# A change to a kernel

A Trainium2 kernel in Tile. Each change is traced through the code before it is run; then its result is given, and at the end why.

## The inputs

From the reference program:

~~~python
D_MODEL = 1024
BATCH = 1
SEQ = 1024
DEPTH = 2
GRID_W = 64
CTX_LEN = 256
N_BRANCH = 4
BRANCH_W = 256
EPS = 1e-6
ROPE_BASE = 10000.0
BLOCK = 128
NEG_INF = -1e30
POOL_WINDOWS = (2, 4, 8, 16)
POOL_GROUP = BRANCH_W // len(POOL_WINDOWS)
MLA_HEADS = 4
MLA_NOPE = 64
MLA_ROPE = 32
MLA_V = 64
MLA_Q_RANK = 192
MLA_KV_RANK = 128
DIFF_HEADS = 4
DIFF_QK = 32
DIFF_V = 2 * DIFF_QK
SWA_HEADS = 4
SWA_KV_HEADS = 2
SWA_HEAD = 64
SWA_WINDOW = 128
SPLITS = (
    ('pool_in', BRANCH_W),
    ('mla_cq', MLA_Q_RANK),
    ('mla_ckv', MLA_KV_RANK),
    ('mla_kr', MLA_ROPE),
    ('diff_q', DIFF_HEADS * 2 * DIFF_QK),
    ('diff_k', DIFF_HEADS * 2 * DIFF_QK),
    ('diff_v', DIFF_HEADS * DIFF_V),
    ('swa_q', SWA_HEADS * SWA_HEAD),
    ('swa_k', SWA_KV_HEADS * SWA_HEAD),
    ('swa_v', SWA_KV_HEADS * SWA_HEAD),
    ('gates', N_BRANCH * BRANCH_W),
    ('merge', N_BRANCH * D_MODEL),
)
IN_COLS = sum(w for _, w in SPLITS)
_drawn_inputs = setup_inputs
def setup_inputs(seed: int = 0) -> dict:
    key = jax.random.key(seed)
    ks = jax.random.split(key, 24)
    L = DEPTH
    def nrm(k, shape, s):
        return jax.random.normal(k, shape, jnp.float32) * s
    return {
        'x': nrm(ks[0], (BATCH, SEQ, D_MODEL), 1.0),
        'c': nrm(ks[1], (BATCH, D_MODEL), 1.0),
        'ctx': nrm(ks[2], (BATCH, CTX_LEN, D_MODEL), 1.0),
        'c_ctx': nrm(ks[3], (D_MODEL,), 1.0),
        'w_mod': nrm(ks[4], (L, D_MODEL, 3 * D_MODEL), 0.5 * D_MODEL ** -0.5),
        'b_mod': nrm(ks[5], (L, 3 * D_MODEL), 0.01),
        'g_pre': 1.0 + nrm(ks[6], (L, D_MODEL), 0.05),
        'g_post': 1.0 + nrm(ks[7], (L, D_MODEL), 0.05),
        'w_in': nrm(ks[8], (L, D_MODEL, IN_COLS), D_MODEL ** -0.5),
        'w_pool': nrm(ks[9], (L, len(POOL_WINDOWS), POOL_GROUP, POOL_GROUP), POOL_GROUP ** -0.5),
        's_pool': 1.0 + nrm(ks[10], (L, BRANCH_W), 0.05),
        'g_cq': 1.0 + nrm(ks[11], (L, MLA_Q_RANK), 0.05),
        'w_uq': nrm(ks[12], (L, MLA_Q_RANK, MLA_HEADS * (MLA_NOPE + MLA_ROPE)), MLA_Q_RANK ** -0.5),
        'g_ckv': 1.0 + nrm(ks[13], (L, MLA_KV_RANK), 0.05),
        'w_uk': nrm(ks[14], (L, MLA_KV_RANK, MLA_HEADS * MLA_NOPE), MLA_KV_RANK ** -0.5),
        'w_uv': nrm(ks[15], (L, MLA_KV_RANK, MLA_HEADS * MLA_V), MLA_KV_RANK ** -0.5),
        'lam_q1': nrm(ks[16], (L, DIFF_QK), 0.1),
        'lam_k1': nrm(ks[17], (L, DIFF_QK), 0.1),
        'lam_q2': nrm(ks[18], (L, DIFF_QK), 0.1),
        'lam_k2': nrm(ks[19], (L, DIFF_QK), 0.1),
        'g_diff': 1.0 + nrm(ks[20], (L, DIFF_V), 0.05),
        'sink': nrm(ks[21], (L, SWA_HEADS), 0.5),
        'w_br': nrm(ks[22], (L, N_BRANCH, BRANCH_W, D_MODEL), BRANCH_W ** -0.5),
        'w_out': nrm(ks[23], (L, D_MODEL, D_MODEL), D_MODEL ** -0.5),
    }
def setup_inputs(seed=0):
    import zlib
    import numpy as np
    out = dict(_drawn_inputs(seed))
    spreads = {}
    factors = {'b_mod': 3.038,
     'g_post': 2.801,
     's_pool': 3.756,
     'g_cq': 8.0,
     'g_ckv': 8.0,
     'lam_q1': 4.642,
     'lam_q2': 5.247,
     'lam_k2': 5.109,
     'g_diff': 4.497,
     'sink': 64.0}
    for name, (base, spread) in spreads.items():
        noise = np.random.default_rng([zlib.crc32(name.encode()), seed]).standard_normal(out[name].shape)
        drawn = base * np.exp(spread * noise) if base else spread * noise
        out[name] = __import__('jax').numpy.asarray(drawn.astype(out[name].dtype))
    for name, factor in factors.items():
        out[name] = (out[name] * factor).astype(out[name].dtype)
    return out
~~~

## The kernel

This version passes the check below. Parts that the changes do not touch are left out, as marked.

~~~python
import math
from contextlib import ExitStack
import concourse.bass as bass
import concourse.tile as tile
from concourse import mybir
from concourse._compat import with_exitstack
F = mybir.dt.float32
R = mybir.dt.float32r
AF = mybir.ActivationFunctionType
ALU = mybir.AluOpType
AX = mybir.AxisListType
DRAM = bass.MemoryType.DRAM
# ... lines 13 to 21 left out
ALL = [(0, 512), (512, 512), (1024, 256)]
LAT = [(0, 512), (512, 512)]
W_CKV, W_CQ0, W_DQ, W_DK, W_DV, W_SQ, W_SK, W_SV, W_POOL, W_G, W_M, W_X, W_O = 0, 1, 2, 4, 6, 8, 10, 11, 12, 14, 22, 54, 55
WT = 128 * 8 * 128
@with_exitstack
def kernel_body(ctx: ExitStack, tc: tile.TileContext, A: dict, out: bass.AP):
# ... lines 28 to 124 left out
    class Later:
# ... lines 126 to 128 left out
        def add(self, gen, delay):
            self.gens.append([gen, self.now + delay])
        def tick(self, us):
            self.now += us
            while self.gens and self.gens[0][1] <= self.now:
                g = self.gens[0]
                d = next(g[0], None)
                if d is None:
                    self.gens.pop(0)
# ... lines 138 to 141 left out
        def drain(self):
            while self.gens:
                self.tick(1.0)
# ... lines 145 to 149 left out
    class RowMods:
# ... lines 151 to 158 left out
        def load(self, n):
# ... lines 160 to 172 left out
        def step(self):
# ... lines 174 to 178 left out
            self.load(self.at)
            self.load(self.at + 1)
            w = self.w.pop(self.at)
# ... lines 182 to 188 left out
    def col_rs(acc, n, p):
        nt = n // 128
        pc = ps_o.tile([128, 512], F, name="acc", tag="acc")[:, 0:nt]
        for i in range(nt):
            nc.tensor.matmul(pc[:, i:i + 1], acc[:, i * 128:(i + 1) * 128], ones[:, 0:1], start=True, stop=True)
        rs = p.tile([128, 4], F, name="crs", tag="crs")[:, 0:nt]
        ts(rs, pc, 1.0 / D, EPS, ALU.mult, ALU.add)
        tt(rs, rs, nhalf[:, 0:nt], ALU.pow, nc.gpsimd)
        return rs
    def square_ones(p):
        o = p.tile([128, 128], F, name="sq1", bufs=1)
        nc.gpsimd.memset(o, 1.0)
        return o
    def spread(rs, n, p, sq1):
        nt = n // 128
        dg = p.tile([128, 4, 128], F, name="dg", tag="dg", bufs=1)
        for i in range(nt):
            ts(dg[:, i], ident, rs[:, i:i + 1])
        rb = ps_t.tile([128, 4, 128], F, name="pt", tag="pt").rearrange("p a b -> p (a b)")
        for i in range(nt):
            nc.tensor.matmul(rb[:, i * 128:(i + 1) * 128], sq1, dg[:, i], start=True, stop=True)
        return rb[:, 0:n]
    def sum_sq(acc, x, k, p, e=None):
        if k == 0:
            act(acc, x, AF.Square)
        else:
            q = p.tile([128, 512], F, name="sq", tag="sq", bufs=3)[:, 0:x.shape[-1]]
            act(q, x, AF.Square)
            tt(acc, acc, q, ALU.add, e)
    class Stream:
        def __init__(self):
            self.p = pool("ws", 2)
            self.cur = {}
        def load(self, key, tiles=None, e=nc.gpsimd, use=None):
            l, i = key
            if use is not None:
                key = key + (use,)
            if key in self.cur:
                return
            m = 96 if i == W_X else 128
            raw = self.p.tile([128, KT, 128], F, name="wraw", tag="wraw")[:, :, 0:m]
            if i >= W_O:
                src = A["w_out"][l, i - W_O]
            else:
                off = l * (54 * WT + 128 * 8 * 96) + i * WT
                src = A["w_in"][off:off + 128 * 8 * m].rearrange("(p k c) -> p k c", p=128, k=KT)
            dma(raw, src)
            wh, wl = tiles or [self.p.tile([128, KT, 128], R, name=n, tag=n) for n in ("wh", "wl")]
            split(raw, wh[:, :, 0:m], wl[:, :, 0:m], e)
            self.cur[key] = (wh, wl, m)
        def group(self, key, ps, c0, n, ks, xh=None, xl=None):
            wh, wl, m = self.cur[key]
            mm3(ps, lambda k: wh[:, k, 0:m], lambda k: wl[:, k, 0:m],
                xh or (lambda k: H(0, k, c0, n)), xl or (lambda k: H(1, k, c0, n)), ks, KT)
        def body(self, key, chunks, evac, keep=False, pre=None):
            m = self.cur[key][2]
            for c0, n in chunks:
                if pre:
                    pre(c0, n)
                ps = dense_ps(n, m)
                for k in range(KT):
                    self.group(key, ps, c0, n, [k])
                    if k == KT - 1:
                        evac(ps, c0, n)
                    yield 3 * n / 512 * 0.216
            if not keep:
                del self.cur[key]
    class Dense:
        def __init__(self, l):
            self.l = l
            self.items = []
            self.gen = None
            self.owed = 0.0
            self.ticks = []
        def add(self, name, load, body):
            self.items.append((name, load, body))
        def tile(self, st, i, chunks, evac, pre=None):
            self.add(i, lambda: st.load((self.l, i)), lambda: st.body((self.l, i), chunks, evac, pre=pre))
        def step(self):
            while True:
# ... lines 269 to 275 stand in the diff
                    nxt = [it for it in self.items if it[1]]
                    if nxt:
                        nxt[0][1]()
                try:
                    c = next(self.gen)
                    for t in self.ticks:
                        t.tick(c)
                    return c
                except StopIteration:
                    self.gen = None
        def fill(self, us):
            self.owed += us
            while self.owed > 0:
                c = self.step()
                if c is None:
                    self.owed = 0
                    return
                self.owed -= c
        def until(self, name):
            while any(it[0] == name for it in self.items):
                self.step()
            while self.gen is not None:
                try:
                    next(self.gen)
                except StopIteration:
                    self.gen = None
            self.owed = 0.0
    def startup(es, three, crow):
        p = pool("su", 2, es, side="right")
        sq1 = square_ones(p)
        m0 = mods[0]
        sums = p.tile([128, KT, 2], F, name="sums", bufs=1)
        x0 = h_tile(0, 1, F)
        x1a, x1b = (h_tile(a, 2, F).rearrange("p k n -> p (k n)").rearrange("p (k n) -> p k n", k=4) for a in range(2))
        jk = p.tile([128, D], F, name="jk", bufs=1)
        tiles = [p.tile([128, KT, 128], R, name=f"w2{i}", bufs=1) for i in range(2)]
        x2 = p.tile([128, KT, 256], F, name="x2", bufs=1)
        h_tile(0, 0)
        h_tile(1, 0)
        def X(k, c0):
            return x0[:, k] if c0 == 0 else x2[:, k] if c0 == SEQ else (x1a, x1b)[k // 4][:, k % 4]
        def fetch(c0, n, ks=range(0, KT, 2)):
            for k in ks:
                x = x0 if c0 == 0 else x2 if c0 == SEQ else (x1a, x1b)[k // 4]
                j = k % 4 if c0 == 512 else k
                dma(x[:, j:j + 2], A["xt"][k:k + 2, :, c0:c0 + n].rearrange("k p n -> p k n"))
        rbs = {}
        def scaled(c0, n, e=None):
            acc = p.tile([128, 512], F, name="nacc", tag="nacc")[:, 0:n]
            for k in range(KT):
                sum_sq(acc, X(k, c0), k, p, e)
            yield
            rs = col_rs(acc, n, p)
            yield
            rbs[c0] = spread(rs, n, p, sq1)
            yield
        def finish(k, c0, n):
            c = 0 if c0 < SEQ else 1
            x, hi, lo = X(k, c0), H(0, k, c0, n), H(1, k, c0, n)
            a, b = m0.ab[:, 1, k, c:c + 1], m0.ab[:, 0, k, c:c + 1]
            if c0:
                stt(x, x, a, rbs[c0], ALU.mult, ALU.mult)
                act(hi, x, AF.Identity, bias=b)
                stt(lo, x, b, hi.bitcast(F), ALU.add, ALU.subtract)
            else:
                act(x, x, AF.Identity, scale=a, bias=b)
                split(x, hi, lo)
        mw, wm = {}, {}
        def mod_load(k):
            if k < KT:
                mw[k] = p.tile([128, KT, 128], F, name="wmod", tag="wmod", bufs=3)
                dma(mw[k], A["w_mods"][k])
                wm[k] = p.tile([128, D], F, name="wmr", tag="wmr", bufs=WMB)
                dma(wm[k], A["w_modt"][0, 8 + k])
        rows = {}
        def mod_rows(k):
            if k < KT:
                w = mw.pop(k)
                ps = dense_ps(512)
                for i in range(KT):
# ... lines 356 to 359 left out
        def mod_run(k):
            if k < KT:
                r, ps = rows.pop(k)
# ... lines 363 to 369 left out
        st.load((0, three[0]), None, nc.vector)
        mod_load(0)
        st.load((0, three[1]), None, nc.vector)
        mod_load(1)
        st.load((0, three[2]), tiles, nc.vector)
# ... lines 375 to 429 left out
    def layer(l, es_prev):
# ... lines 431 to 433 left out
        dense = Dense(l)
# ... lines 435 to 478 left out
        with ExitStack() as es:
# ... lines 480 to 486 left out
            for c in ALL[1 if l == 0 else 0:]:
                if l:
                    later.upto(lambda: c[0] in ready)
                for i in three:
                    if i != W_CQ0 or c in qch:
                        for us in st.body((l, i), [c], z_of(i), True):
# ... lines 493 to 498 left out
            if es_prev:
                later.drain()
# ... lines 501 to 529 left out
        def roped(w, dst, chunks, scale, heads, hd, tabs):
            keep = {}
            def ev1(ps, c0, n):
                if c0 == 0:
                    vals.drain()
                    keep[0] = p2.tile([128, T], F, name="zt1", tag="zt1", bufs=1)
                act(keep[0][:, c0:c0 + n], ps, scale=scale)
            dense.tile(st, w, chunks, ev1)
# ... lines 538 to 553 left out
            dense.tile(st, w + 1, chunks, ev2, pre)
        def values(w, dst, h0):
            keep = {}
            def ev(ps, c0, n):
                if c0 == 0:
                    vals.drain()
                    keep[0] = p2.tile([128, T], F, name="zt1", tag="zt1", bufs=1)
                act(keep[0][:, c0:c0 + n], ps)
                if (c0, n) == ALL[-1]:
                    vals.add(tr(), 2.0)
            dense.tile(st, w, ALL, ev)
# ... lines 565 to 577 left out
                    yield 1.6
        def keys_swa():
            keep = {}
            def pre(c0, n):
                keep["t"] = table("C64k", c0, n), table("Ss", c0, n)
            def ev(ps, c0, n):
                z = f32("zc", n)
                act(z, ps)
                vals.add(rest(z, swap(z, n), keep["t"], c0, n), 2.0)
            def rest(z, zs, tabs, c0, n):
                tt(z, z, tabs[0], ALU.mult)
                tt(zs, zs, tabs[1], ALU.mult, nc.gpsimd)
                tt(z, z, zs, ALU.add)
                spl(z, *(lambda h, a=a: dma(heads_inner(skd[a, :, :, c0:c0 + n]), h) for a in range(2)))
                yield 0.1
            dense.tile(st, W_SK, ALL, ev, pre)
        def gates(j):
            def ev(ps, c0, n):
                z = f32("zc", n)
                act(z, ps)
                dma(zgd[j, :, c0:c0 + n], z)
            dense.tile(st, W_G + j, qch, ev)
        def pooled():
            LP = 8 + SEQ + 8 + CTX + 8
            H_, L_ = slice(64, 128), slice(0, 64)
            wph = p2.tile([128, 2, 128], R, name="wph", bufs=1)
            wpl = p2.tile([128, 2, 128], R, name="wpl", bufs=1)
            spc = p2.tile([128, 2], F, name="spc", bufs=1)
            keep = {}
            def pos(c0):
                return c0 + 8 if c0 < SEQ else c0 + 16
            def weights():
                wpr = f32("zc", 256).rearrange("p (a b) -> p a b", a=2)
                nc.gpsimd.memset(wpr, 0.0)
                for g in range(4):
                    o = 64 * (g % 2)
                    dma(wpr[o:o + 64, g // 2, o:o + 64], A["w_pool"][l, g])
                split(wpr, wph, wpl)
                dma(spc, A["s_pool"][l].rearrange("(j p) -> p j", p=128))
            for j in range(2):
                def ev(ps, c0, n, j=j):
                    if c0 == 0:
                        vals.drain()
                        if j == 0:
                            weights()
                        keep[j] = p2.tile([128, LP], F, name="up", tag="zt1", bufs=1)
                        nc.gpsimd.memset(keep[j], 0.0)
                    act(keep[j][:, pos(c0):pos(c0) + n], ps)
                dense.tile(st, W_POOL + j, qch, ev)
                def rest(j=j):
                    for c0, n in qch:
                        up = keep[j][:, pos(c0) - 8:pos(c0) + n + 8]
                        w = n + 16
                        a = f32("t1", w)
                        b = f32("t2", w)
                        tt(a[:, 1:w], up[:, 0:w - 1], up[:, 1:w], ALU.add)
                        if j == 0:
                            tt(b[H_, 8:8 + n], a[H_, 7:7 + n], a[H_, 9:9 + n], ALU.add)
                        else:
                            tt(b[:, 2:w - 1], a[:, 1:w - 2], a[:, 3:w], ALU.add)
                            tt(a[:, 4:w - 3], b[:, 2:w - 5], b[:, 6:w - 1], ALU.add)
                            tt(b[H_, 8:8 + n], a[H_, 4:4 + n], a[H_, 12:12 + n], ALU.add)
                        nc.vector.tensor_copy(out=b[L_, 8:8 + n], in_=a[L_, 8:8 + n])
                        rc = f32("tab_C", n)
                        dma(rc, A["rcnt"][j, :, c0:c0 + n])
                        t1 = f32("tab_S", n)
                        tt(t1, b[:, 8:8 + n], rc, ALU.mult)
                        tt(t1, t1, up[:, 8:8 + n], ALU.subtract)
                        hl_ = {}
                        spl(t1, lambda h: hl_.__setitem__(0, h), lambda h: hl_.__setitem__(1, h))
                        ps = dense_ps(n)
                        mm3(ps, lambda k: wph[:, j], lambda k: wpl[:, j], lambda k: hl_[0], lambda k: hl_[1], [0], 1)
                        yv = f32("zc", n)
                        act(yv, ps, scale=spc[:, j:j + 1])
                        dma(yd[0][j, :, c0:c0 + n], yv)
                        yield 0.65 * n / 512
                dense.add(f"pool{j}", None, rest)
        vals, ups = Later(), Later()
        dense.ticks = [ahead_, vals, ups]
        values(W_DV, dvd, 0)
# ... lines 658 to 671 stand in the diff
            dma(t[0:n], A[name][l, n0:n0 + n].unsqueeze(1))
            return t[0:n]
        def wsplit(name, r0, rows, cols):
            raw = f32("zc", cols)[0:rows]
            dma(raw, A[name][l, r0:r0 + rows])
            h = p1b.tile([128, cols], R, name=f"{name}{r0}h")[0:rows]
            lo = p1b.tile([128, cols], R, name=f"{name}{r0}l")[0:rows]
            split(raw, h, lo)
            return h, lo
        gkv = gcol("g_ckv", 0, 128)
        gq0 = gcol("g_cq", 0, 128)
        gq1 = gcol("g_cq", 128, 64)
        wq0 = wsplit("w_uq", 0, 128, 384)
        wq1 = wsplit("w_uq", 128, 64, 384)
        wuk = wsplit("w_uk", 0, 128, 256)
        wuv = wsplit("w_uv", 0, 128, 256)
        def stage(i):
            return tuple(p2.tile([128, 512], R, name=t, tag=t) for t in ("sh", "sl"))
        c32 = p1b.tile([128, T], F, name="c32")
        dma(c32, A["Cm"])
        kr = slice(64, 96)
        def key_rope():
            zs, t, sk = (lat_tile(i, F) for i in range(3))
            dma(sk[kr], A["Sk"][kr])
            dma(zs[64:80], z1[80:96])
            dma(zs[80:96], z1[64:80])
            yield 2.5
            tt(t[kr], z1[kr], c32[kr], ALU.mult)
            tt(zs[kr], zs[kr], sk[kr], ALU.mult, nc.gpsimd)
            yield 3.0
            tt(t[kr], t[kr], zs[kr], ALU.add)
            kh, kl = lat_tile(0, R), lat_tile(2, R)
            split(t[kr], kh[kr], kl[kr])
            dma(mkr[0], kh[kr])
            dma(mkr[1], kl[kr])
            yield 3.0
        rows_ = rsd.rearrange("(a t) p -> a (t p)", a=2)
        def norm_row(which, c0, n):
            rb = p1b.tile([128, 512], F, name="rb", tag="rb", bufs=NB)[:, 0:n]
            dma(rb, rows_[which:which + 1, c0:c0 + n].broadcast_to([128, n]))
            return rb
        def normed(z, rows, g, rb, c0, n, h, lo):
            f = z[0:rows, c0:c0 + n]
            stt(f, f, g, rb[0:rows], ALU.mult, ALU.mult)
            split(f, h[0:rows, c0:c0 + n], lo[0:rows, c0:c0 + n])
        sc = 96 ** -0.5
        def latent_ps(n):
            return ps_t.tile([128, 4, 128], F, name="pt", tag="pt").rearrange("p a b -> p (a b)")[:, 0:n]
        def put(i, ps, n, dh, dl, scale=None):
            hi, lo = (x[:, 0:n] for x in stage(i))
            if scale is None:
                act(hi, ps)
                tt(lo, ps, hi.bitcast(F), ALU.subtract)
            else:
                act(hi, ps, scale=scale)
                stt(lo, ps, scale, hi.bitcast(F), ALU.mult, ALU.subtract)
            dh(hi)
            dl(lo)
        cnt_ = [0]
        def up_k(c0, n, j):
            cs_, ws = slice(c0, c0 + n), slice(j * 128, (j + 1) * 128)
            ps = latent_ps(n)
            mm3(ps, lambda k: wuk[0][:, ws], lambda k: wuk[1][:, ws],
                lambda k: kvh[:, cs_], lambda k: kvl[:, cs_], [0], 1)
            cnt_[0] += 1
            put(cnt_[0], ps, n, lambda h: dma(heads_inner(mk[0, 2 * j:2 * j + 2, :, cs_]), h),
                lambda h: dma(heads_inner(mk[1, 2 * j:2 * j + 2, :, cs_]), h))
        def up_v(t0):
            ps = latent_ps(512)
            for i in range(2):
                ks, o = slice((t0 + i) * 128, (t0 + i + 1) * 128), ps[:, i * 256:i * 256 + 256]
                nc.tensor.matmul(o, kvh[:, ks], wuv[0], start=True, stop=False)
                nc.tensor.matmul(o, kvh[:, ks], wuv[1], start=False, stop=False)
                nc.tensor.matmul(o, kvl[:, ks], wuv[0], start=False, stop=True)
            for i in range(2):
                cnt_[0] += 1
                c = cnt_[0]
                v = p2.tile([128, 4, 2, 64], R, name="vm", tag="sh" if c % 2 else "sl")
                pv_ = ps[:, i * 256:i * 256 + 256].rearrange("p (h c) -> p h c", h=4)
                act(v[:, :, 0, :], pv_)
# ... lines 752 to 815 left out
        dense.until(W_DQ + 1)
        while ups.gens or ahead_.gens:
            dense.step()
        vals.drain()
        dense.fill(FILL[l]["pre"])
# ... lines 821 to 860 left out
        def pv_steps(Ps, vt, kts, dst):
# ... lines 862 to 877 left out
            def apply(g):
# ... lines 879 to 881 left out
                th, tl = st_.pop(g)
# ... lines 883 to 890 left out
            def step(g):
                if len(pend) == 2:
                    pend.pop(0)()
# ... lines 894 to 907 left out
        def mla_units():
            for h in range(4):
# ... lines 910 to 915 left out
                for p, ch, kts in pairs:
                    def load(h=h, c0=p * 256):
# ... lines 918 to 939 left out
                    yield (1, h), keys, load, run
        def diff_units():
            for h in range(4):
# ... lines 943 to 952 left out
                for p, ch, kts in pairs:
                    def load(h=h, c0=p * 256):
# ... lines 955 to 959 left out
                    def run(kv, qt, h=h, p=p, ch=ch, kts=kts):
                        Ps, Pm = [], {}
                        k0, nk = kts[0] * 128, len(kts) * 128
                        def score(i, mp):
                            qs = slice(i * 128, (i + 1) * 128)
                            t = 2 * p + i
                            s1 = ssum[2][:, h, t:t + 1]
                            ps = scores()
                            for b0, n in ch:
                                last["s"] = nc.tensor.matmul(ps[:, b0 - k0:b0 - k0 + n], qt[:, mp, qs],
                                                             kv[mp][:, b0:b0 + n], start=True, stop=True)
                            P = prob(nk)
                            m_ = kp.tile([128, 1], F, name="m", tag="m")
                            if mp:
                                s2 = kp.tile([128, 2], F, name="s2", tag="s2")
                                softmax(ps[:, 0:nk], P, m_, s2[:, 0:1])
                                Pm[i] = P, s2
                                return
                            softmax(ps[:, 0:nk], P, m_, s1)
                            P2, s2 = Pm.pop(i)
                            r = s2[:, 1:2]
                            nc.vector.reciprocal(out=r, in_=s2[:, 0:1])
                            stt(r, r, nlam, s1, ALU.mult, ALU.mult)
                            if i == 0:
                                ts(P2, P2, r, 1.0, ALU.mult, ALU.mult, nc.gpsimd)
                                tt(P, P, P2, ALU.add, nc.gpsimd)
                            else:
                                stt(P, P2, r, P, ALU.mult, ALU.add)
                            Ps.append(P)
                        return ([lambda i=i, mp=mp: score(i, mp) for i in range(2) for mp in (1, 0)],
                                lambda: pv_steps(Ps, kv[2], kts, lambda o: dma(yd[2][h, :, p * 256:p * 256 + 256], o)))
                    yield (2, h), keys, load, run
        def swa_units():
            for g in range(2):
                def keys(g=g):
                    ks = []
                    for a in range(2):
                        k = key_tile()
                        for rep in range(2):
                            dma(k[64 * rep:64 * rep + 64], skd[a, g])
                        ks.append(k)
                    return ks[0], ks[1], val_tile(svd[g])
                for b in range(nq):
                    def view(qt):
                        return qt.rearrange("p a c -> p (a c)")[:, 0:256].rearrange("p (h c) -> p h c", h=2)
                    def load(g=g, b=b):
                        qt = q_tile()
                        for a in range(2):
                            dma(view(qt)[64 * a:64 * a + 64],
                                sqd[a, 2 * g:2 * g + 2, :, b * 128:b * 128 + 128].rearrange("h d n -> d h n"))
                        return qt
                    def run(kv, qt, g=g, b=b):
                        qv = view(qt)
                        wins = [w for w in (b - 1, b, b + 1) if 0 <= w < 8] if b < 8 else []
                        nk = 256 + 128 * len(wins)
                        segs = [(256, 1024, 256)]
                        if wins:
                            segs.append((512, wins[0] * 128, len(wins) * 128))
                        Ps = []
                        def score(i):
                            ps = scores()
                            for o0, k0, n in segs:
                                for a in range(2):
                                    nc.tensor.matmul(ps[:, o0:o0 + n], qv[:, i, :], kv[a][:, k0:k0 + n],
                                                     start=a == 0, stop=a == 1)
                            P = prob(nk)
                            h = 2 * g + i
                            mask = None
                            if b == 0:
                                mask = smask.rearrange("p (a c) -> p a c", a=2)[:, :, 0:256]
                            elif wins:
                                mask = smask[:, 0:nk]
                            softmax(ps[:, 256:256 + nk], P, negm[3][:, h, b:b + 1], ssum[3][:, h, b:b + 1], mask, h)
                            Ps.append(P)
                        def dst(o):
                            dma(yd[3][2 * g:2 * g + 2, :, b * 128:b * 128 + 128].rearrange("h d n -> d h n"),
                                o.rearrange("p (h n) -> p h n", h=2))
                        return ([lambda: score(0), lambda: score(1)],
                                lambda: pv_steps(Ps, kv[2], [8, 9] + wins, dst))
                    yield (3, g), keys, load, run
        units = [u for f in (diff_units, mla_units, swa_units) for u in f()]
        kvs, qts = {}, {}
        def prefetch(i):
# ... lines 1043 to 1049 stand in the diff
                    kvs[key] = keys()
                if i not in qts:
                    qts[i] = load()
        def close_row(r):
            s = ssum[r]
            if r == 3:
                for h in range(4):
                    e = c1.tile([128, nq], F, name="e", tag="e")
                    act(e, negm[3][:, h], AF.Exp, bias=sink[:, h:h + 1])
                    tt(s[:, h], s[:, h], e, ALU.add)
            nc.vector.reciprocal(out=s, in_=s)
            to_rows(s.rearrange("p h t -> p (h t)"), 4 * nq, rdd[r, 0:4 * nq], dense_ps(512))
        todo = []
        prefetch(0)
        last.clear()
        for i, (key, keys, load, run) in enumerate(units):
            mains, after = run(kvs[key], qts.pop(i))
            us, turns = FILL[l][key[0]], TURNS[key[0]]
            f = us / (len(mains) + sum(turns))
            for a, main in enumerate(mains):
                main()
                if a == 0:
                    prefetch(i + 1)
                dense.fill(f)
                n = turns[a]
                while todo and (todo[0][0] < i - 1 or a and n):
                    todo.pop(0)[1]()
                    dense.fill(f)
                    n -= 1
            todo += [(i, g) for g in after()]
            nxt = units[i + 1][0][0] if i + 1 < len(units) else None
            if nxt != key[0] and key[0] != 2:
                close_row(key[0])
        for _, g in todo:
            dense.fill(1.0)
            g()
# ... lines 1086 to 1092 stand in the diff
        es_y, es_r = ExitStack(), ExitStack()
        es_t = ExitStack()
        mp = pool(f"mp{l}", 1, es_g)
        mq_ = pool(f"mq{l}", 1, es_t, side="right")
        ya = pool(f"ya{l}", 2, es_y)
        tp = pool(f"tp{l}", 2, es_y)
        rp = pool(f"rp{l}", 1, es_r, side="right")
        yb = pool(f"yb{l}", 1, es_r, side="right")
        p3s = scores()
        gd = mp.tile([128, 1], F, name="gd")
        dma(gd, A["gdr"][l].unsqueeze(1))
        ts(gd, gd, 1.0 - lam_init)
        mts = [(mp, mq_)[i > 0].tile([128, KT, n], F, name=f"m{i}") for i, (_, n) in enumerate(qch)]
        def M(k, c0, n):
            ci = c0 // 512
            return mts[ci][:, k, c0 - 512 * ci:c0 - 512 * ci + n]
        def tmp(tag, n):
            return tp.tile([128, 512], F, name=tag, tag=tag, bufs=1)[:, 0:n]
        def load_y(r, j, c0, n):
            y = tmp("yb" if r == 0 and c0 == 512 else "ya", n)
            if r == 0:
                dma(y, yd[0][j, :, c0:c0 + n])
                return y, None
            yb = tmp("yb", n)
            dma(y, yd[r][2 * j:2 * j + 2, 0:64, c0:c0 + n].rearrange("h c n -> c h n"))
            dma(yb, yd[r][2 * j:2 * j + 2, 64:128, c0:c0 + n].rearrange("h c n -> c h n"))
            return y, yb
        def join_y(r, y, yb):
            if r:
                late(tt(y, y, yb, ALU.add))
            return y
        def diff_norm():
            acc = p3s[:, 0:4 * nq].rearrange("p (h t) -> p h t", h=4)
            for j in range(2):
                for c0, n in qch:
                    ld = load_y(2, j, c0, n)
                    yield 3.5
                    y = join_y(2, *ld)
                    s = tmp("yb", n)
                    act(s, y, AF.Square)
                    yield 2.5
                    for i in range(n // 128):
                        nc.tensor.matmul(acc[:, 2 * j:2 * j + 2, c0 // 128 + i], s[:, i * 128:(i + 1) * 128], blk,
                                         start=True, stop=True)
            s1 = ssum[2]
            ms = negm[2]
            tt(s1, s1, s1, ALU.mult)
            ts(s1, s1, EPS)
            stt(ms, acc, 1.0 / 64, s1, ALU.mult, ALU.add)
            msf = ms.rearrange("p h t -> p (h t)")
            tt(msf, msf, nhalf[:, 0:4 * nq], ALU.pow, nc.gpsimd)
            yield 9.0
            to_rows(msf, 4 * nq, rdd[2, 0:4 * nq], p3s[:, 512:1024])
        def gated_y(r, j):
            for c0, n in qch:
                ld = load_y(r, j, c0, n)
                g = tmp("rb" if r == 0 and c0 == 512 else "g", n)
                dma(g, zgd[2 * r + j, :, c0:c0 + n])
                if r > 0:
                    rb = tmp("rb", n)
                    src = rdd[r, 2 * j * nq:(2 * j + 2) * nq].rearrange("(h t) p -> h (t p)", h=2)[:, c0:c0 + n]
                    dma(rb, src.unsqueeze(0).broadcast_to([64, 2, n]))
                yield GY[0]
                y = join_y(r, *ld)
                sg = tmp("sgy", n)
                late(act(sg, g, AF.Sigmoid))
                tt(g, g, sg, ALU.mult, nc.gpsimd if r else None)
                if r > 0:
                    if r == 2:
                        stt(y, y, gd, rb, ALU.mult, ALU.mult)
                    else:
                        tt(y, y, rb, ALU.mult)
                yield GY[1]
                late(tt(y, y, g, ALU.mult))
                yt = (yb if (2 * r + j) % 3 == 2 else ya).tile([128, 2, n], R, name="yt", tag=f"yt{c0}")
                ygs[r, j, c0] = yt
                act(yt[:, 0], y)
                last["y"] = tt(yt[:, 1], y, yt[:, 0].bitcast(F), ALU.subtract)
                yield GY[2]
        ygs = {}
# ... lines 1173 to 1177 left out
        def branch_mm(r, d, sg, bh, bl):
            for c0, n in qch:
# ... lines 1180 to 1191 left out
                if c0 == 0 and "y" in last:
                    behind(t, last.pop("y"))
# ... lines 1194 to 1203 left out
        st.load((l, W_M))
        rm = RowMods([(0, 16 + q) for q in range(KT)] + [(1, q) for q in range(3 * KT)], rp, p3s[:, 1024:1536]) if l == 0 else None
        def some(body, n):
            for _ in range(n):
                us = next(body, None)
# ... lines 1209 to 1211 left out
        for q, (r, d) in enumerate(order):
            i = W_M + r * 8 + d
            if q + 1 < len(order):
                st.load((l, i + 1))
            else:
                st.load((l, W_O), use=0)
# ... lines 1218 to 1233 left out
            body = st.body((l, i), qch, ev)
            some(body, KT)
            if prev:
                if prev[1] == 0:
                    prep.drain()
# ... lines 1239 to 1244 left out
            for _ in range(3):
                some(body, KT)
# ... lines 1247 to 1254 left out
        def post(c0, n, acc):
# ... lines 1256 to 1276 left out
            for k in range(KT):
# ... lines 1278 to 1281 left out
                x = xi.pop(k)
# ... lines 1283 to 1316 left out
        def ahead(q):
            if stay:
                if q < KT:
                    st.load((l, W_O + q), kept(q) if q < KT - 1 else None, nc.vector, q)
            elif q < len(steps):
# ... lines 1322 to 1324 left out
                st.load((l, W_O + steps[q][1]), tiles, nc.vector, q)
            elif l + 1 < DEPTH:
                i = three[q - len(steps)]
                tiles = [wos[0].tile([128, KT, 128], R, name="w", tag="w") for _ in range(2)] if i == W_CQ0 else None
                st.load((l + 1, i), tiles, nc.vector)
# ... lines 1330 to 1370 left out
    later.drain()
    es_prev.close()
def _layout(inp):
    import numpy as np
    a = {k: np.asarray(v) for k, v in inp.items()}
# ... lines 1376 to 1378 left out
    for n, w in (("pool", 256), ("cq", 192), ("ckv", 128), ("kr", 32), ("dq", 256), ("dk", 256), ("dv", 256),
                 ("sq", 256), ("sk", 128), ("sv", 128), ("gates", 1024), ("merge", 4096)):
# ... lines 1381 to 1390 left out
    cols = np.concatenate([run("ckv", 128), run("cq", 128), halves(off["dq"], 8, 32), halves(off["dk"], 8, 32),
                           run("dv", 256), halves(off["sq"], 4, 64), halves(off["sk"], 2, 64), run("sv", 128),
                           run("pool", 256), run("gates", 256), off["gates"] + 256 + inner(6), run("merge", 4096)])
# ... lines 1394 to 1447 left out
    return {k: np.ascontiguousarray(v) for k, v in r.items()}
_OUT = (D, SEQ)
def kernel(**inputs):
# ... lines 1451 to 1457 left out
    for name, a in _layout(inputs).items():
# ... lines 1459 to 1465 left out
~~~

## The check

Each version is built for the chip and then run in the instruction-level simulator with its race detector on. The run must end, and the outputs must be finite and agree with the reference within bounds. A version can fail by a data race, a semaphore race, a deadlock, NaN or inf, wrong values, a read of memory that it has not written, or a refusal by the build. The simulator fills memory that was never written with NaN and refuses most reads of bytes that still belong to an earlier tile. Tile gives a tile its slot at its first write; tiles of one tag take their slots in the order in which the code first writes them, while other ready work may be reordered; a deadlock over slots is found when the kernel is built. The race detector takes semaphore waits and drains, with what follows from them, as order. Queue order serves between TensorE's matmuls and transposes, except in the row-tile case below; on another engine it does not order a compute instruction's write after an earlier compute instruction's read, whatever the distance. It also counts as data races, when nothing orders them, two engines on one PSUM bank and 32-partition quadrant, reads included; two matmuls from different row tiles of one tiling mode into one bank and quadrant; and two Pool instructions in which different Q7 cores both read or both write the same 16 partitions, the cores being counted from each operand's start partition. A wait on an engine's compute instruction covers its earlier compute instructions. Most reads of SBUF or PSUM bytes last written under another tensor's name are refused, padding included.

## Change 1, to the kernel above

~~~diff
--- before.py
+++ after.py
@@ -269,7 +269,7 @@
                 if self.gen is None:
                     if not self.items:
                         return None
-                    name, load, body = self.items.pop(0)
+                    self.name, load, body = self.items.pop(0)
                     if load:
                         load()
                     self.gen = body()
@@ -658,14 +658,12 @@
         values(W_DV + 1, dvd, 2)
         roped(W_DK, dkd, ALL, 1.0, 8, 16, ("C32", "S32"))
         roped(W_DQ, dqd.rearrange("m a d n -> a m d n"), qch, 32 ** -0.5, 8, 16, ("C32", "S32"))
-        for j in range(4):
+        for j in range(8):
             gates(j)
         values(W_SV, svd, 0)
         keys_swa()
         roped(W_SQ, sqd, qch, 64 ** -0.5, 4, 32, ("C64", "S64"))
         pooled()
-        for j in range(4, 8):
-            gates(j)
         p1b = pool(f"mlb{l}", 1, es_m)
         def gcol(name, n0, n):
             t = p1.tile([128, 1], F, name=name + str(n0))
@@ -1043,7 +1041,7 @@
             if i < len(units):
                 key, keys, load, _ = units[i]
                 if key[0] == 3:
-                    if any(it[0] == W_SQ + 1 for it in dense.items):
+                    if any(it[0] == W_SQ + 1 for it in dense.items) or dense.gen and dense.name == W_SQ + 1:
                         dense.until(W_SQ + 1)
                     vals.drain()
                 if key not in kvs:
@@ -1086,7 +1084,8 @@
         while pend:
             dense.fill(1.0)
             pend.pop(0)()
-        dense.until(W_G + 7)
+        dense.until("pool1")
+        vals.drain()
         es_a.close()
         es_p.close()
         es_g = ExitStack()
~~~

### Trace

1. The hunks in order.
 - `Dense.step`: the popped item's name goes into `self.name` instead of a local.
 - Queue order: `gates(4..7)` (tags `zc`, rows `zgd[4..7]`, weights `W_G + 4..7`) move ahead of `values(W_SV)`, `keys_swa`, `roped(W_SQ)` and `pooled()`, so `pooled()` is now last.
 - `prefetch`: the key-3 test also fires when the running generator is `W_SQ + 1`.
 - After the units: `dense.until("pool1")` and `vals.drain()` replace `dense.until(W_G + 7)`.

2. Is `self.name` always set before it is read? `dense.gen and dense.name == ...` reads it only when `gen` is not None. `gen` is assigned only in `step`, after the pop that sets `name`. `__init__` has no `name`, but `gen = None` short-circuits. A generator object is truthy. No AttributeError arises.

3. Does the item order stay consistent with weight prefetch? `step` loads the popped item, then the next item with a load. `Stream` has `bufs=2` for `wh`/`wl`. Each body deletes its key at its end, and `load` returns at once for a present key. With gates 0..7 consecutive: at gate 3, gate 4 is loaded; at gate 7, `W_SV` is loaded. Two live tiles at a time, as before. After `W_POOL`, `pool0` has load None; `nxt` is the first item with a load, `W_POOL + 1`, already fetched or fetched then. After `W_POOL + 1` is popped, no loading item remains; formerly `W_G + 4` was next. Then `st.load((l, W_M))` comes after the `until`, with both slots free.

4. Who needs the moved work, and when? `zgd[4..7]` is read in `gated_y` for r 2 and 3, after the units. All gates precede `pool1` in the list, so `until("pool1")` finishes them. `yd[0]` is written by `rest` of `pool0` and `pool1`, also finished: `while any(it[0] == name ...)` steps until the item is popped, then the `gen` loop exhausts it. If `pool1` was already popped, the second loop finishes the generator. The name string "pool1" equals f"pool{j}" at j=1.

5. Does the swa data exist when the swa units prefetch? Before, `W_SQ + 1` was in `items` or popped; a popped, still-running generator was not finished by the old test. The new test covers it. Which hazard does this address? `sqd` written by `ev2` chunks not yet traced would be read too early. With the new disjunct `until(W_SQ + 1)` runs: first loop finds none in items, second loop exhausts the generator. If the item is in `items`, the first loop steps until popped and the second ends it. The deferred generators that store `svd` and `skd` were already run by the `vals.drain()` at `W_SQ`'s first chunk. `swa_v` and `swa_k` come before `W_SQ` in the list, so both are covered.

6. `until`'s second loop calls `next(self.gen)` without ticking `ticks`. Do later generators stay pending? In `prefetch` the drain follows. At the end the new `vals.drain()` follows. For layer's first `until(W_DQ + 1)`, `W_DQ + 1` still precedes all gates; `vals.drain()` follows.

7. Tag `zt1`, `bufs=1`: `values`, `roped` and `pooled` all use it, and each first chunk calls `vals.drain()` before a new tile. For j=0 `up` is read in `rest`, which runs as dense item `pool0` before `W_POOL + 1` begins, so its reads are emitted before the new tile's first write. Order `W_SQ`, `W_SQ + 1`, `W_POOL`, `pool0`, `W_POOL + 1`, `pool1` is unchanged. The `vals.drain()` at `W_SQ`'s first chunk closes the remaining swa rest before `up` of j=0.

8. Could evacuation stages conflict: `weights()` takes `zc`, split at once. Gates' `zc` is short-lived. `keys_swa` holds `z` from `zc` in a deferred `rest` with delay 2.0; meanwhile, other `zc` users could cycle. Next items after `keys_swa` were and remain `W_SQ`; the following `zc` allocations there are identical. The predecessor is also `values(W_SV)`, as before. That leaves `W_DQ + 1` followed by gates 0..3 unchanged, and gate 7 to `W_SV` like gate 3.

9. What now runs late? The total dense work is equal, but the fill rate places the items by owed time. With four gates earlier, `W_SV..W_SQ + 1` come later, so the key-3 prefetch may need `until` in bulk. That is trace-time emission inside `main`/`prefetch`, after `main()` of a unit; `dense_ps` and scores use separate calls. The old code already contained this path. In `pool0`/`pool1`, `mm3` on `dense_ps` is interleaved with swa units, or executed at the end with `es_a` still open.

10. Does late `rest` outlive a pool? `wph`, `spc`, `zt1`, `t1` are in `p2` or behind `f32`; `es_a.close()` and `es_p.close()` come after `until("pool1")`. The old order had `pool1` before gates 4..7, finished too. The f32 pool's definition is left out, but gates used it to the same moment. `rest` writes `yd[0]`; `load_y(0, ...)` reads it later as DRAM traced through Tile dependencies.

11. `close_row` uses `dense_ps(512)`; a dense group mid-accumulation holds its own PSUM tile. The bulk `until` closes at a body's end; `fill` may stop mid-group as before. A paused group's tile would be reused only after its evacuation is emitted later: a deadlock question if several tiles are live at once meanwhile. Per pause, `close_row` takes one; the buffer count is on a left-out line, and gate bodies could pause there in the earlier version the same way as `W_POOL` bodies can. `rest` itself finishes its `ps` within one trip, so it holds less.

12. Riskiest access: the swa reads of `sqd`, closed by `or dense.gen and dense.name == W_SQ + 1` with `dense.until(W_SQ + 1)`; next the final `yd[0]`, closed by `dense.until("pool1")`. No fault follows from the printed lines; a pass is forecast.

Verdict before the run: it passes the check (chance of passing: 83 in 100).

### Result

The version passed the check. It also gave the right result on a Trainium2 chip.

## Why change 1 passed

A near version produced NaN or inf:

~~~text
NonfiniteError: sqd_96 has 16384 nan elements, 100%
~~~

From that version to this one:

~~~diff
--- before.py
+++ after.py
@@ -270,5 +270,5 @@
                     if not self.items:
                         return None
-                    name, load, body = self.items.pop(0)
+                    self.name, load, body = self.items.pop(0)
                     if load:
                         load()
@@ -1042,5 +1042,5 @@
                 key, keys, load, _ = units[i]
                 if key[0] == 3:
-                    if any(it[0] == W_SQ + 1 for it in dense.items):
+                    if any(it[0] == W_SQ + 1 for it in dense.items) or dense.gen and dense.name == W_SQ + 1:
                         dense.until(W_SQ + 1)
                     vals.drain()
~~~

The easiest place to break is the first sliding-window query load. `load` in `swa_units` reads `sqd[a, 2 * g:2 * g + 2, :, b * 128:b * 128 + 128]` from DRAM, and `roped(W_SQ, ...)` fills `sqd`.

Dense bodies are generators that may stand half done. `step` pops an item before running its body, so an item that is running is no longer in `dense.items`. The old test looks only there. With four more gates ahead of `W_SQ + 1`, that body can be running when a key-3 unit is prefetched. The old test is then false, `until` is skipped, and `vals.drain()` cannot run work that has not been queued yet.

The near version differs only by lacking `self.name` and the added `or dense.gen and dense.name == W_SQ + 1`. Its message counts 16384 NaN elements, 100%. One such read holds 2 × 64 × 128 = 16384 elements, so it likely is one query load issued before its store. Which unit it was is not printed.

With the addition, `until` skips its first loop and runs the generator to its end. A DRAM read placed in the program before its write has no write to wait for, and the simulator fills memory that was never written with NaN.

The kernel before the change had the old test too; four fewer gates stood ahead of `W_SQ + 1`, so it likely had finished by then.

The trace in hindsight. The forecast was right. Step 5 decided it: "a popped, still-running generator was not finished by the old test" is exactly the near version's fault, and the step names the disjunct that closes it. Step 2 rightly cleared the new attribute.



Step 11 rested on the buffer count behind `dense_ps`, which is left out, and step 10 partly on the left-out definitions of `f32` and the closed pools. The pass settles the first doubt for this version: no slot deadlock at the build. The chip run gave the right result as well.

To carry over. When queued work is moved later in a list drained by generators, check that every "is it done" test before a read of its output covers the item already popped and still running, not only those still queued.
